# A change to a kernel

A Trainium2 kernel in Tile for eight cores. Each change is traced through the code before it is run; then its result is given, and at the end why.

## The inputs

From the reference program:

~~~python
D_MODEL = 1024
BATCH = 1
SEQ = 512
DEPTH = 1
N_FOURIER_GROUPS = 4
FOURIER_GROUP_DIM = 128
FOURIER_WIDTH = N_FOURIER_GROUPS * FOURIER_GROUP_DIM
DIL_PATTERNS = ((128, 1), (512, 4), (2048, 16))
N_DIL_GROUPS = 3
HEADS_PER_DIL_GROUP = 4
DIL_HEAD_DIM = 64
DIL_HEADS = N_DIL_GROUPS * HEADS_PER_DIL_GROUP
DIL_WIDTH = DIL_HEADS * DIL_HEAD_DIM
DIL_OUT_WIDTH = HEADS_PER_DIL_GROUP * DIL_HEAD_DIM
MEM_LEN = 256
MEM_HEADS = 4
MEM_HEAD_DIM = 128
MEM_WIDTH = MEM_HEADS * MEM_HEAD_DIM
N_BRANCHES = 3
COL_A_END = FOURIER_WIDTH
COL_B_END = COL_A_END + 3 * DIL_WIDTH
COL_C_END = COL_B_END + MEM_WIDTH
COL_TOTAL = COL_C_END + N_BRANCHES * D_MODEL
REL_BUCKETS = 32
REL_MAX_DIST = 1024
PEER_HEADS = 8
PEER_KEYS = 128
PEER_EXPERTS = PEER_KEYS * PEER_KEYS
PEER_QUERY_DIM = 128
PEER_HALF = PEER_QUERY_DIM // 2
PEER_TOPK = 16
PEER_CHUNK = 128
ALPHA = (2.0 * DEPTH) ** 0.25
BETA = (8.0 * DEPTH) ** -0.25
LN_EPS = 1e-5
NEG_INF = -1e30
_drawn_inputs = setup_float32
def setup_float32(seed: int = 0) -> dict:
    key = jax.random.key(0)
    ks = jax.random.split(key, 24)
    f32 = jnp.float32
    def nrm(k, shape, scale):
        return jax.random.normal(k, shape, f32) * scale
    return {
        "x": nrm(ks[0], (BATCH, SEQ, D_MODEL), 1.0),
        "mem": nrm(ks[1], (BATCH, MEM_LEN, D_MODEL), 1.0),
        "rel_bias": nrm(ks[2], (REL_BUCKETS, DIL_HEADS), 0.5),
        "ln0_g": 1.0 + nrm(ks[3], (D_MODEL,), 0.02),
        "ln0_b": nrm(ks[4], (D_MODEL,), 0.02),
        "w_in": nrm(ks[5], (DEPTH, D_MODEL, COL_TOTAL), D_MODEL ** -0.5),
        "b_in": nrm(ks[6], (DEPTH, COL_TOTAL), 0.02),
        "w_a": nrm(ks[7], (DEPTH, FOURIER_WIDTH, D_MODEL), FOURIER_WIDTH ** -0.5),
        "w_b": nrm(ks[8], (DEPTH, DIL_OUT_WIDTH, D_MODEL), DIL_OUT_WIDTH ** -0.5),
        "w_c": nrm(ks[9], (DEPTH, MEM_WIDTH, D_MODEL), MEM_WIDTH ** -0.5),
        "w_mem_kv": nrm(ks[10], (DEPTH, D_MODEL, 2 * MEM_WIDTH), D_MODEL ** -0.5),
        "w_o": nrm(ks[11], (DEPTH, D_MODEL, D_MODEL), BETA * D_MODEL ** -0.5),
        "ln1_g": 1.0 + nrm(ks[12], (DEPTH, D_MODEL), 0.02),
        "ln1_b": nrm(ks[13], (DEPTH, D_MODEL), 0.02),
        "w_pq": nrm(ks[14], (DEPTH, D_MODEL, PEER_HEADS * PEER_QUERY_DIM), D_MODEL ** -0.5),
        "sub_keys1": nrm(ks[15], (DEPTH, PEER_KEYS, PEER_HALF), PEER_HALF ** -0.5),
        "sub_keys2": nrm(ks[16], (DEPTH, PEER_KEYS, PEER_HALF), PEER_HALF ** -0.5),
        "u_tab": nrm(ks[17], (DEPTH, PEER_EXPERTS, D_MODEL), D_MODEL ** -0.5),
        "v_tab": nrm(ks[18], (DEPTH, PEER_EXPERTS, D_MODEL), BETA),
        "ln2_g": 1.0 + nrm(ks[19], (DEPTH, D_MODEL), 0.02),
        "ln2_b": nrm(ks[20], (DEPTH, D_MODEL), 0.02),
    }
def setup_float32(seed=0):
    import zlib
    import numpy as np
    out = dict(_drawn_inputs(seed))
    spreads = {}
    factors = {'b_in': 3.191, 'ln2_g': 2.836, 'ln2_b': 2.949}
    for name, (base, spread) in spreads.items():
        noise = np.random.default_rng([zlib.crc32(name.encode()), seed]).standard_normal(out[name].shape)
        drawn = base * np.exp(spread * noise) if base else spread * noise
        out[name] = __import__('jax').numpy.asarray(drawn.astype(out[name].dtype))
    for name, factor in factors.items():
        out[name] = (out[name] * factor).astype(out[name].dtype)
    return out
def setup_inputs():
    return {k: jnp.asarray(v).astype(jnp.bfloat16) for k, v in setup_float32(0).items()}
~~~

## The kernel

This version passes the check below. Parts that the changes do not touch are left out, as marked.

~~~python
import math
import numpy as np
import ml_dtypes
import concourse.bass as bass
import concourse.tile as tile
from concourse import mybir, masks
BF = mybir.dt.bfloat16
F32 = mybir.dt.float32
U32 = mybir.dt.uint32
AF = mybir.ActivationFunctionType
ALU = mybir.AluOpType
AX = mybir.AxisListType
P = 128
ALPHA = 2.0 ** 0.25
EPS = 1e-5
GROUPS = [list(range(8))]
def input_shard_spec():
    ax = ("core_a", "core_b", "hbm")
    return {"u_tab": (None, ax, None), "v_tab": (None, ax, None)}
def _bucket(rel):
    half, max_exact = 16, 8
    ret = np.where(rel > 0, half, 0)
    n = np.abs(rel)
    nf = np.maximum(n, 1).astype(np.float32)
    large = max_exact + (
        np.log(nf / np.float32(max_exact)) / np.float32(math.log(1024 / max_exact)) * np.float32(half - max_exact)
    ).astype(np.int32)
    large = np.minimum(large, half - 1)
    return ret + np.where(n < max_exact, n, large)
def _onehot_table():
    t = np.zeros((33, 9, 256), np.float32)
    D = np.arange(256) - 127
# ... lines 33 to 49 left out
def _dft_seq():
    out = np.zeros((2, 128, 4, 2, 256), np.float64)
    pos = np.arange(512)
    tok = 4 * (pos % 128) + pos // 128
    for h in range(2):
        cols = tok[h * 256:(h + 1) * 256]
        for r in range(4):
            rows = tok[r * 128:(r + 1) * 128]
            ang = 2 * np.pi * ((rows[:, None] * cols[None, :]) % 512) / 512
            out[h, :, r, 0] = np.cos(ang) / math.sqrt(512)
            out[h, :, r, 1] = -np.sin(ang) / math.sqrt(512)
    return out.reshape(2, 128, 2048).astype(ml_dtypes.bfloat16)
def _const_bf():
    c = np.zeros((128, 640), np.float64)
    c[:, 0:128] = np.eye(128)
    c[:, 128:256] = np.arange(128)[None, :]
    a = np.arange(128)
    ang = 2 * np.pi * ((a[:, None] * a[None, :]) % 128) / 128
    c[:, 256:384] = np.cos(ang) / math.sqrt(128)
    c[:, 384:512] = np.sin(ang) / math.sqrt(128)
    c[:, 512:640] = np.eye(128)[::-1]
    return c.astype(ml_dtypes.bfloat16)
def kernel(tc, ins, outs):
    nc = tc.nc
    out = outs[0]
    PE, DVE, ACT, POOL, SP = nc.tensor, nc.vector, nc.scalar, nc.gpsimd, nc.sync
# ... lines 76 to 86 left out
    with es:
        per = es.enter_context(tc.sbuf_pool(name="per", bufs=1))
# ... lines 89 to 91 left out
        ps = es.enter_context(tc.psum_pool(name="ps", bufs=1))
        dram = es.enter_context(tc.tile_pool(name="dram", bufs=1, space=bass.MemoryType.DRAM))
        early_cm = tc.sbuf_pool(name="early", bufs=1)
        early = early_cm.__enter__()
        es.enter_context(tc.manual_schedule())
        def mm(shape=(P, 512), dt=F32, name="mm", bufs=4):
            return ps.tile(list(shape), dt, name=name, tag=name, bufs=bufs)
        def tpt():
            return mm([P, 1024], BF, "tp", 2)
        def a2a(outap, inap, **kw):
            with tc.collective(replica_groups=GROUPS, shared_outs=[outap], sems=1) as cc:
                (recv,) = cc.sems
                inc = cc.remote_dma_broadcast_einops(outap, inap, remote_sem=recv, **kw)
                cc.wait_inc(recv, inc, acquire=[outap])
        xr = x.rearrange("(i r) d -> r i d", r=4)
        xt = [early.tile([P, 1024], BF, name="xt%d" % r) for r in range(4)]
        for r in range(4):
            SP.dma_start(out=xt[r][:], in_=xr[r, :, :])
        cb = per.tile([P, 640], BF, name="cb")
        oht = early.tile([33, 9 * 256], BF, name="oht", tag="s1")
        ACT.dma_start(out=cb[:], in_=cbd[:, :])
        ACT.dma_start(out=oht[:], in_=ohd[:, :])
        ident = cb[:, 0:128]
# ... lines 115 to 117 left out
        rw = early.tile([32, P], BF, name="rw")
        rw2 = early.tile([32, P], BF, name="rw2")
        relb = early.tile([33, 3], BF, name="relb")
        mhalf = per.tile([P, 1], F32, name="mhalf")
        onesf = per.tile([P, P], F32, name="onesf")
        onesb = per.tile([P, P], BF, name="onesb")
        keys = per.tile([P, 2, P], BF, name="keys")
        POOL.memset(rw[:], 0.0)
        POOL.memset(relb[:], 1.0)
        POOL.memset(mhalf[:], -0.5)
        with nc.allow_non_contiguous_dma(reason="small bias columns"):
            POOL.dma_start(out=relb[0:32, :], in_=ins["rel_bias"][:, :].rearrange("b (g j) -> b g j", g=3)[:, :, bass.ds(u, 1)].rearrange("b g j -> b (g j)"))
        POOL.dma_start(out=rw[0:8, :], in_=ins["ln0_g"][:].rearrange("(k p) -> k p", p=P))
        POOL.dma_start(out=rw[8:16, :], in_=ins["ln0_b"][:].rearrange("(k p) -> k p", p=P))
        POOL.dma_start(out=rw[16:17, :], in_=b_in[0:512].rearrange("(g c) -> g c", g=4)[bass.ds(u, 1), :])
        POOL.dma_start(out=rw[17:18, :], in_=b_in[2816:3328].rearrange("(g c) -> g c", g=4)[bass.ds(u, 1), :])
        POOL.dma_start(out=rw[18:21, :], in_=b_in[3328:6400].rearrange("(s b c) -> s b c", b=3, s=8)[bass.ds(pid, 1), :, :].rearrange("s b c -> (s b) c"))
        POOL.dma_start(out=rw[21:30, 0:64], in_=b_in[512:2816].rearrange("(g j c) -> g j c", g=9, j=4)[:, bass.ds(u, 1), :].rearrange("g j c -> (g j) c"))
        memt = early.tile([P, 2, 1024], BF, name="memt")
        SP.dma_start(out=memt[:], in_=ins["mem"][0, :, :].rearrange("(m p) d -> p m d", p=P))
        wB = early.tile([P, 8, 9, 64], BF, name="wB")
        w_in_k = w_in.rearrange("(k p) c -> k p c", p=P)
        for k in range(8):
            src = w_in_k[k, :, 512:2816].rearrange("p (g j c) -> p g j c", g=9, j=4)[:, :, bass.ds(u, 1), :]
            SP.dma_start(out=wB[:, k, :, :], in_=src.rearrange("p g j c -> p g (j c)"))
        xo = early.tile([64, 1024], BF, name="xo")
        xs = x.rearrange("(a i r) d -> r a i d", a=2, r=4)
        SP.dma_start(out=xo[:], in_=xs[bass.ds(pid // 2, 1), bass.ds(pid % 2, 1), :, :].rearrange("r a i d -> (r a i) d"))
        wA = early.tile([P, 8, P], BF, name="wA")
        SP.dma_start(out=wA[:], in_=w_in[:, 0:512].rearrange("(k p) (g c) -> p k g c", p=P, g=4)[:, :, bass.ds(u, 1), :].rearrange("p k g c -> p k (g c)"))
        wC = early.tile([P, 8, P], BF, name="wC")
        SP.dma_start(out=wC[:], in_=w_in[:, 2816:3328].rearrange("(k p) (g c) -> p k g c", p=P, g=4)[:, :, bass.ds(u, 1), :].rearrange("p k g c -> p k (g c)"))
        wkv = early.tile([P, 8, 2, P], BF, name="wkv")
        wkv_src = ins["w_mem_kv"][0, :, :].rearrange("(k p) (s g c) -> p k s g c", p=P, s=2, g=4)
        for s in range(2):
            SP.dma_start(out=wkv[:, :, s, :], in_=wkv_src[:, :, s, bass.ds(u, 1), :].rearrange("p k g c -> p k (g c)"))
        def rstd(dst, ve, n=P):
            POOL.tensor_tensor(out=dst, in0=ve, in1=mhalf[0:n, :], op=ALU.pow)
        def bn(src, n, name):
            st = early.tile([P, 2, 6], F32, name=name + "st", bufs=3)
            for c in range(2):
                DVE.bn_stats(st[0:n, c, :], src[:, c * 512:(c + 1) * 512])
            mv = early.tile([P, 2], F32, name=name + "mv", bufs=3)
            DVE.bn_aggr(mv[0:n, :], st[0:n, :, :].rearrange("p a b -> p (a b)"))
            DVE.tensor_scalar_add(mv[0:n, 1:2], mv[0:n, 1:2], EPS)
            return mv
        acc = early.tile([P, 4], F32, name="acc")
        junk = early.tile([P, 1024], BF, name="junk")
        rsx = [early.tile([P, 1], F32, name="rsx%d" % r) for r in range(4)]
        bank = [mm([P, 1024], BF, "mm", 4) for _ in range(4)]
        btab = early.tile([18, P], BF, name="btab")
        def astats(j, r):
            ACT.activation(junk[:], xt[r][:], AF.Identity, accum_out=acc[:, 2 * j:2 * j + 1])
            ACT.activation(junk[:], xt[r][:], AF.Square, accum_out=acc[:, 2 * j + 1:2 * j + 2])
        def table():
            pb = mm([P, 1024], F32, "sc", 1)
            for c in range(18):
                g = 0 if c < 14 else (1 if c < 16 else 2)
                PE.matmul(pb[:, c:c + 1], oht[:, c * P:(c + 1) * P], relb[:, g:g + 1], start=True, stop=True)
            b18 = early.tile([P, 18], BF, name="b18")
            ACT.copy(b18[:], pb[:, 0:18])
            tp = tpt()
            PE.transpose(tp[0:18, 0:P], b18[:], ident)
            ACT.copy(btab[:], tp[0:18, 0:P])
        def norm(r, mean):
            if mean is not None:
                DVE.tensor_scalar(xt[r][:], xt[r][:], mean, rsx[r][:], ALU.subtract, ALU.mult)
            for k in range(8):
                PE.transpose(bank[k // 2][:, (k % 2) * 512 + r * P:(k % 2) * 512 + (r + 1) * P], xt[r][:, k * P:(k + 1) * P], ident)
        mean13 = {}
        def mstats(j, r):
            mean13[r] = early.tile([P, 1], F32, name="mean%d" % r)
            DVE.tensor_scalar_mul(mean13[r][:], acc[:, 2 * j:2 * j + 1], 1.0 / 1024.0)
            msq = early.tile([P, 1], F32, name="msq%d" % r)
            DVE.tensor_scalar(msq[:], mean13[r][:], mean13[r][:], EPS, ALU.mult, ALU.subtract)
            vv = early.tile([P, 1], F32, name="vv%d" % r)
            DVE.scalar_tensor_tensor(out=vv[:], in0=acc[:, 2 * j + 1:2 * j + 2], scalar=1.0 / 1024.0, in1=msq[:], op0=ALU.mult, op1=ALU.subtract)
            rstd(rsx[r][:], vv[:])
        mv0 = bn(xt[0], P, "l0")
        rstd(rsx[0][:], mv0[:, 1:2])
        astats(0, 1)
        table()
        mv2 = bn(xt[2], P, "l0")
        rstd(rsx[2][:], mv2[:, 1:2])
        norm(0, mv0[:, 0:1])
        mstats(0, 1)
        norm(2, mv2[:, 0:1])
        nb1 = early.tile([P, 1], F32, name="nb1")
        DVE.scalar_tensor_tensor(out=nb1[:], in0=mean13[1][:], scalar=-1.0, in1=rsx[1][:], op0=ALU.mult, op1=ALU.mult)
        ACT.activation(xt[1][:], xt[1][:], AF.Identity, bias=nb1[:], scale=rsx[1][:])
        mv3 = bn(xt[3], P, "l0")
        rstd(rsx[3][:], mv3[:, 1:2])
        norm(1, None)
        memT = early.tile([P, 8, 256], BF, name="memT", tag="s1")
        mtp = []
        for k2 in range(2):
            tp = tpt()
            for kk in range(4):
                for m in range(2):
                    k = k2 * 4 + kk
                    PE.transpose(tp[:, kk * 256 + m * P:kk * 256 + (m + 1) * P], memt[:, m, k * P:(k + 1) * P], ident)
            mtp.append(tp)
        pt = mm([P, 2048], BF, "sc", 1)
        PE.transpose(pt[:, 0:32], rw[:, :], ident[0:32, 0:32])
        norm(3, mv3[:, 0:1])
        cols = per.tile([P, 32], F32, name="cols")
        ACT.copy(cols[:], pt[:, 0:32])
        h0T = early.tile([P, 8, 512], BF, name="h0T")
        for k in range(8):
            src = bank[k // 2][:, (k % 2) * 512:(k % 2 + 1) * 512]
            if k // 2 % 2 == 0:
                ACT.activation(h0T[:, k, :], src, AF.Identity, bias=cols[:, 8 + k:9 + k], scale=cols[:, k:k + 1])
            else:
                DVE.tensor_scalar(h0T[:, k, :], src, cols[:, k:k + 1], cols[:, 8 + k:9 + k], ALU.mult, ALU.add)
        hQ = early.tile([P, 8, 256], BF, name="hQ")
        DVE.tensor_copy(out=hQ[:], in_=h0T[:].rearrange("p k (h c) -> p k h c", h=2)[:, :, bass.ds(half, 1), :].rearrange("p k h c -> p k (h c)"))
        bAf, bCf = cols[:, 16:17], cols[:, 17:18]
        bBf = cols[:, 21:30]
        bscr = dram.tile([18, P], BF, name="bscr")
        SP.dma_start(out=bscr[:, :], in_=btab[:])
        dft = early.tile([P, 4, 2, 256], BF, name="dft")
        SP.dma_start(out=dft[:].rearrange("p r s c -> p (r s c)"), in_=dftd[bass.ds(half, 1), :, :].rearrange("o p f -> p (o f)"))
        flat = bscr[:, :].rearrange("a b -> (a b)")
        B0 = early.tile([P, 2, 4, P], BF, name="B0")
        B12 = early.tile([P, 2, P], BF, name="B12")
        def hankel(start, m):
            v = flat[bass.ds(start, m * 256)].rearrange("(t c) -> t c", c=256)[:, 0:P]
            v = v.unsqueeze(0).to_broadcast([P, m, P])
            pairs = [list(e) for e in v.ap]
            pairs[0] = [1, P]
            return bass.AP(v.tensor, v.offset, pairs)
        for l in range(2):
            SP.dma_start(out=B0[:, l, :, :], in_=hankel((3 - l - 2 * half) * 256, 4))
        SP.dma_start(out=B12[:], in_=hankel(7 * 256, 2))
        bV = early.tile([P, 3, 64], BF, name="bV")
        SP.dma_start(out=bV[:], in_=b_in[2048:2816].rearrange("(g j c) -> g j c", g=3, j=4)[:, bass.ds(u, 1), :].rearrange("g j c -> g (j c)").partition_broadcast(P))
        wG = early.tile([P, 8, 384], BF, name="wG")
# ... lines 255 to 259 left out
        wa = mid.tile([P, 4, 1024], BF, name="wa")
        wc = mid.tile([P, 4, 1024], BF, name="wc")
        wb = mid.tile([P, 2, 1024], BF, name="wb")
# ... lines 263 to 266 left out
        SP.dma_start(out=keys[:, 0, 0:64], in_=ins["sub_keys1"][0, :, :])
        SP.dma_start(out=keys[:, 1, 64:128], in_=ins["sub_keys2"][0, :, :])
        for i in range(3):
            uraws[i] = per.tile([P, 1024], BF, name="uraw", bufs=6)
            SP.dma_start(out=uraws[i][:], in_=ur[i, :, :])
        wo = mid.tile([P, 8, 1024], BF, name="wo")
        def wload(ks):
            for k in ks:
                SP.dma_start(out=wo[:, k, :], in_=ins["w_o"][0, k * P:(k + 1) * P, :])
        bGh = early.tile([P, 3], F32, name="bGh")
# ... lines 277 to 282 left out
        osend = early.tile([P, 8, 3, 64], BF, name="osend")
        POOL.memset(osend[:], 0.0)
        POOL.tensor_scalar_mul(bGh[:], cols[:, 18:21], 0.5)
        identf = per.tile([P, P], F32, name="identf")
        DVE.tensor_copy(out=identf[:], in_=ident)
        mvo = bn(xo, 64, "lo")
        rso = early.tile([P, 1], F32, name="rso")
        rstd(rso[0:64, :], mvo[0:64, 1:2], 64)
        xor = early.tile([64, 1024], F32, name="xor")
        DVE.tensor_scalar(xor[:], xo[:], mvo[0:64, 0:1], rso[0:64, :], ALU.subtract, ALU.mult)
        xresT = per.tile([P, 8, 64], F32, name="xresT")
        ga0 = early.tile([P, 16], F32, name="ga0")
        DVE.tensor_scalar_mul(ga0[:], cols[:, 0:16], ALPHA)
        def residual():
            pxo = mm()
            for k in range(8):
                PE.transpose(pxo[:, k * 64:(k + 1) * 64], xor[:, k * P:(k + 1) * P], identf[0:64, 0:64])
            DVE.tensor_tensor(out=xresT[:], in0=pxo[:].rearrange("p (k t) -> p k t", k=8), in1=ga0[:, 0:8].unsqueeze(2).to_broadcast([P, 8, 64]), op=ALU.mult)
            DVE.tensor_tensor(out=xresT[:], in0=xresT[:], in1=ga0[:, 8:16].unsqueeze(2).to_broadcast([P, 8, 64]), op=ALU.add)
        def proj(lhs, rhs, n_out, n):
            pz = mm()
            for k in range(8):
                PE.matmul(pz[0:n_out, 0:n], lhs(k), rhs(k), start=(k == 0), stop=(k == 7))
            return pz
        full = lambda k: h0T[:, k, :]
        own = lambda k: hQ[:, k, :]
        wBf = wB[:].rearrange("p k g c -> p k (g c)")
        k0T = early.tile([64, 512], BF, name="k0T")
        zAT = early.tile([P, 512], BF, name="zAT")
        pz = mm([P, 1024], F32, "sc", 1)
        for k in range(8):
            PE.matmul(pz[0:64, 0:512], wBf[:, k, 192:256], h0T[:, k, :], start=(k == 0), stop=(k == 7))
            PE.matmul(pz[:, 512:1024], wA[:, k, :], h0T[:, k, :], start=(k == 0), stop=(k == 7))
        ACT.activation(k0T[:], pz[0:64, 0:512], AF.Identity, bias=bBf[0:64, 3:4])
        ACT.activation(zAT[:], pz[:, 512:1024], AF.Identity, bias=bAf)
        qT = early.tile([64, 3, 256], BF, name="qT")
        pz = proj(lambda k: wBf[:, k, 0:64], own, 64, 256)
        DVE.tensor_scalar(qT[:, 0, :], pz[0:64, 0:256], bBf[0:64, 0:1], 0.125, ALU.add, ALU.mult)
        pz = proj(lambda k: wBf[:, k, 64:192], own, 128, 256)
        DVE.tensor_scalar(qT[:, 1, :], pz[0:64, 0:256], bBf[0:64, 1:2], 0.125, ALU.add, ALU.mult)
        DVE.tensor_scalar(qT[:, 2, :], pz[64:128, 0:256], bBf[0:64, 2:3], 0.125, ALU.add, ALU.mult)
        kT = early.tile([64, 2, 256], BF, name="kT")
        pz = proj(lambda k: wBf[:, k, 256:384], own, 128, 256)
        ACT.activation(kT[:, 0, :], pz[0:64, 0:256], AF.Identity, bias=bBf[0:64, 4:5])
        ACT.activation(kT[:, 1, :], pz[64:128, 0:256], AF.Identity, bias=bBf[0:64, 5:6])
        def scoreB(l):
            sc = mm([P, 1024], F32, "sc", 1)
            cl = slice(l * P, (l + 1) * P)
            PE.matmul(sc[:, 0:512], anti, B0[:, l, :, :].rearrange("p m c -> p (m c)"), start=True, stop=False)
            PE.matmul(sc[:, 512:768], anti, B12[:].rearrange("p g c -> p (g c)"), start=True, stop=False)
            PE.matmul(sc[:, 0:512], qT[:, 0, cl], k0T[:, :], start=False, stop=True)
            for g in range(2):
                PE.matmul(sc[:, 512 + g * P:640 + g * P], qT[:, 1 + g, cl], kT[:, g, cl], start=False, stop=(g == 1))
            nm = early.tile([P, 1], F32, name="nm", bufs=2)
            DVE.tensor_reduce(out=nm[:], in_=sc[:, 0:768], axis=AX.X, op=ALU.max, negate=True)
            pe = early.tile([P, 768], BF, name="pe", bufs=2)
            den = early.tile([P, 1], F32, name="den", bufs=2)
            ACT.activation(pe[:], sc[:, 0:768], AF.Exp, bias=nm[:], accum_out=den[:])
            return pe, den
        def normB(pe, den):
            rd = early.tile([P, 1], F32, name="rd", bufs=2)
            DVE.reciprocal(rd[:], den[:])
            DVE.tensor_scalar_mul(pe[:], pe[:], rd[:])
            return pe
        cscale = 128.0 ** -0.5
        def scoreC():
            scc = mm()
            for l in range(2):
                PE.matmul(scc[:, l * 256:(l + 1) * 256], qcT[:, l * P:(l + 1) * P], KcT[:, :], start=True, stop=True)
            nms = early.tile([P, 2], F32, name="nms")
            DVE.tensor_reduce(out=nms[:], in_=scc[:].rearrange("p (l m) -> p l m", l=2), axis=AX.X, op=ALU.max, negate=True)
            DVE.tensor_scalar_mul(nms[:], nms[:], cscale)
            pe = early.tile([P, 2, 256], BF, name="pec")
            den = early.tile([P, 2], F32, name="denc")
            for l in range(2):
                ACT.activation(pe[:, l, :], scc[:, l * 256:(l + 1) * 256], AF.Exp, bias=nms[:, l:l + 1], scale=cscale, accum_out=den[:, l:l + 1])
            return pe, den
        def normC(pe, den):
            rd = early.tile([P, 2], F32, name="rdc")
            DVE.reciprocal(rd[:], den[:])
            for l in range(2):
                DVE.tensor_scalar_mul(pe[:, l, :], pe[:, l, :], rd[:, l:l + 1])
        V0 = early.tile([P, 4, 64], BF, name="V0")
        V12 = early.tile([P, 2, 2, 64], BF, name="V12")
        Vc = early.tile([P, 2, P], BF, name="Vc")
        KcT = early.tile([P, 256], BF, name="KcT")
        qcT = early.tile([P, 256], BF, name="qcT")
        for k2 in range(2):
            ACT.copy(memT[:, k2 * 4:(k2 + 1) * 4, :].rearrange("p k c -> p (k c)"), mtp[k2][:])
        eB0 = scoreB(0)
        peB = [normB(*eB0)]
        pk = proj(lambda k: wkv[:, k, 0, :], lambda k: memT[:, k, :], 128, 256)
        ACT.copy(KcT[:], pk[:, 0:256])
        pz = proj(lambda k: wC[:, k, :], own, 128, 256)
        ACT.activation(qcT[:], pz[:, 0:256], AF.Identity, bias=bCf)
        pv = mm()
        for r in range(4):
            for k in range(8):
                PE.matmul(pv[:, r * 64:(r + 1) * 64], h0T[:, k, r * P:(r + 1) * P], wBf[:, k, 384:448], start=(k == 0), stop=(k == 7))
        DVE.tensor_tensor(out=V0[:], in0=pv[:, 0:256].rearrange("p (r c) -> p r c", r=4), in1=bV[:, 0:1, :].to_broadcast([P, 4, 64]), op=ALU.add)
        peC, denC = scoreC()
        eB1 = scoreB(1)
        normC(peC, denC)
        pv = mm()
        for l in range(2):
            for k in range(8):
                PE.matmul(pv[:, l * P:(l + 1) * P], hQ[:, k, l * P:(l + 1) * P], wBf[:, k, 448:576], start=(k == 0), stop=(k == 7))
        DVE.tensor_tensor(out=V12[:], in0=pv[:, 0:256].rearrange("p (l g c) -> p l g c", l=2, g=2), in1=bV[:, 1:3, :].unsqueeze(1).to_broadcast([P, 2, 2, 64]), op=ALU.add)
        pk = mm()
        for m in range(2):
            for k in range(8):
                PE.matmul(pk[:, m * P:(m + 1) * P], memT[:, k, m * P:(m + 1) * P], wkv[:, k, 1, :], start=(k == 0), stop=(k == 7))
        ACT.copy(Vc[:].rearrange("p m c -> p (m c)"), pk[:, 0:256])
        gsend = early.tile([P, 8, 3, 64], BF, name="gsend")
        def gate(b):
            pz = proj(lambda k: wG[:, k, b * P:(b + 1) * P], full, 128, 512)
            gt = early.tile([P, 512], BF, name="gt", bufs=2)
            ACT.activation(gt[:], pz[:], AF.Tanh, bias=bGh[:, b:b + 1], scale=0.5)
            DVE.tensor_scalar(gsend[:, :, b, :], gt[:].rearrange("p (s t) -> p s t", s=8), 0.5, 0.5, ALU.mult, ALU.add)
        PQ = early.tile([P, 4, 256], BF, name="PQ")
        def pvB(l):
            tp = tpt()
            for m in range(6):
                PE.transpose(tp[:, m * P:(m + 1) * P], peB[l][:, m * P:(m + 1) * P], ident)
            pT = early.tile([P, 6, P], BF, name="pT", bufs=2)
            DVE.tensor_copy(out=pT[:].rearrange("p m c -> p (m c)"), in_=tp[:, 0:768])
            return pT
        def pvB2(l, pT):
            po = mm()
            for m in range(6):
                vv = V0[:, m, :] if m < 4 else V12[:, l, m - 4, :]
                PE.matmul(po[0:64, 0:P], vv, pT[:, m, :], start=(m == 0), stop=(m == 5))
            for hh in range(2):
                DVE.tensor_copy(out=osend[0:64, hh * 4 + l * 2:hh * 4 + l * 2 + 2, 2, :], in_=po[0:64, 0:P].rearrange("p (a t) -> p a t", a=2))
        def pvC(l):
            tp = tpt()
            for m in range(2):
                PE.transpose(tp[:, m * P:(m + 1) * P], peC[:, l, m * P:(m + 1) * P], ident)
            pT = early.tile([P, 2, P], BF, name="pTc", bufs=2)
            ACT.copy(pT[:].rearrange("p m c -> p (m c)"), tp[:, 0:256])
            return pT
        def pvC2(l, pT):
            po = mm()
            for m in range(2):
                PE.matmul(po[:, 0:P], Vc[:, m, :], pT[:, m, :], start=(m == 0), stop=(m == 1))
            for hh in range(2):
                ACT.copy(osend[:, hh * 4 + l * 2:hh * 4 + l * 2 + 2, 1, :], po[:, 0:P].rearrange("p (a t) -> p a t", a=2))
# ... lines 430 to 450 left out
        orecv = per.tile([P, 8, 192], BF, name="orecv")
        grecv = per.tile([P, 24, 64], BF, name="grecv")
        a2a(orecv[:], osend[:].rearrange("p s b t -> p s (b t)"), rearrange="R p S f -> S p R f")
        gate(0)
        residual()
        gate(1)
        gate(2)
        osel = per.tile([P, 4, 2, 64], BF, name="osel")
        oselb = per.tile([P, 2, 64], BF, name="oselb")
        ov = orecv[:].rearrange("p (h u) f -> p h u f", h=2)
        DVE.tensor_copy(out=osel[:].rearrange("p u b t -> p u (b t)"), in_=ov[:, bass.ds(half, 1), :, 0:128].rearrange("p h u f -> p (h u) f"))
        ovb = orecv[0:64, :, 128:192].rearrange("p (h u e) f -> p h u e f", h=2, e=2)
        for e in range(2):
            DVE.tensor_copy(out=oselb[e * 64:(e + 1) * 64, :, :], in_=ovb[:, bass.ds(half, 1), :, e, :].rearrange("p h u f -> p (h u) f"))
        a2a(grecv[:].rearrange("p (s b) t -> p s (b t)", s=8), gsend[:].rearrange("p s b t -> p s (b t)"), rearrange="R p S f -> S p R f")
        ACT.copy(wo[0:1, 6, 0:1], cb[0:1, 0:1])
        wload(range(6, 8))
        for i in range(3, 6):
            uraws[i] = per.tile([P, 1024], BF, name="uraw", bufs=6)
            SP.dma_start(out=uraws[i][:], in_=ur[i, :, :])
        wpq = mid.tile([P, 8, 1024], BF, name="wpq")
        for k in range(8):
            SP.dma_start(out=wpq[:, k, :], in_=ins["w_pq"][0, k * P:(k + 1) * P, :])
        dsq = per.tile([1, 1], F32, name="dsq")
        ACT.activation(dsq[:], cb[0:1, 0:1], AF.Sqrt)
        UT = big.tile([P, 16, 8, P], BF, name="UT")
        def utrans(i):
            tp = tpt()
            for k in range(8):
                PE.transpose(tp[:, k * P:(k + 1) * P], uraws[i][:, k * P:(k + 1) * P], ident)
            if i in (1, 4):
                DVE.tensor_copy(out=UT[:, i, :, :].rearrange("p k c -> p (k c)"), in_=tp[:])
            else:
                ACT.copy(UT[:, i, :, :].rearrange("p k c -> p (k c)"), tp[:])
        early_cm.__exit__(None, None, None)
        late = es.enter_context(tc.sbuf_pool(name="late", bufs=1, reuse_waits="tile"))
        msum = []
        for b, w in enumerate((wa, wc, wb)):
            nu = 4 if b < 2 else 2
            py = mm()
            for dt in range(8):
                for uu in range(nu):
# ... lines 493 to 495 left out
            yb = late.tile([P, 8, 64], BF, name="yb%d" % b, tag="g2", bufs=8)
            ACT.copy(yb[:].rearrange("p k t -> p (k t)"), py[:])
            DVE.tensor_tensor(out=yb[:], in0=yb[:], in1=gb, op=ALU.mult)
            msum.append(yb)
            if b == 1:
                DVE.tensor_tensor(out=msum[0][:], in0=msum[0][:], in1=msum[1][:], op=ALU.add)
        mT = late.tile([P, 8, 64], BF, name="mT")
        DVE.tensor_tensor(out=mT[:], in0=msum[0][:], in1=msum[2][:], op=ALU.add)
        tp = tpt()
        KBD = per.tile([P, 256], BF, name="KBD")
        for s in range(2):
            PE.transpose(tp[:, s * P:(s + 1) * P], keys[:, s, :], ident)
        PE.transpose(tp[:, 256:288], rw2[:, :], ident[0:32, 0:32])
        DVE.tensor_copy(out=KBD[:], in_=tp[:, 0:256])
        c2 = per.tile([P, 32], F32, name="c2")
        DVE.tensor_copy(out=c2[:], in_=tp[:, 256:288])
        for i in range(3):
            utrans(i)
        pmo = mm()
        for k in range(8):
            for ko in range(8):
                PE.matmul(pmo[:, ko * 64:(ko + 1) * 64], wo[:, k, ko * P:(ko + 1) * P], mT[:, k, :], start=(k == 0 and ko == 0), stop=(k == 7 and ko == 7))
        def uload(i, gate=False):
            uraws[i] = per.tile([P, 1024], BF, name="uraw", bufs=6)
            if gate:
                DVE.tensor_copy(out=uraws[i][0:1, 0:1], in_=hhl[0:1, 0, 0, 0:1])
            SP.dma_start(out=uraws[i][:], in_=ur[i, :, :])
        def bk(ap, n):
            return ap.unsqueeze(1).to_broadcast([P, 8, n])
        def bt(ap, n):
            return ap.unsqueeze(2).to_broadcast([P, 8, n])
        xs2 = late.tile([P, 2, 8, 64], F32, name="xs2", tag="k4")
        DVE.tensor_tensor(out=xs2[:, 0, :, :], in0=pmo[:].rearrange("p (k t) -> p k t", k=8), in1=xresT[:], op=ALU.add)
        xsb = late.tile([P, 8, 2, 64], BF, name="xsb", tag="g2", bufs=8)
        ACT.activation(xsb[:, :, 1, :], xs2[:, 0, :, :], AF.Square)
        DVE.tensor_copy(out=xsb[:, :, 0, :], in_=xs2[:, 0, :, :])
# ... lines 532 to 536 left out
        msq = late.tile([P, 64], F32, name="msq")
        ACT.activation(msq[:], mean, AF.Square)
        var = late.tile([P, 64], F32, name="var")
        DVE.scalar_tensor_tensor(out=var[:], in0=pst[:, 64:128], scalar=EPS, in1=msq[:], op0=ALU.add, op1=ALU.subtract)
        rs = late.tile([P, 64], F32, name="rs")
        ACT.activation(rs[:], var[:], AF.Sqrt)
        DVE.tensor_tensor(out=x1, in0=x1, in1=bk(mean, 64), op=ALU.subtract)
        DVE.reciprocal(rs[:], rs[:])
        DVE.tensor_tensor(out=x1, in0=x1, in1=bt(c2[:, 0:8], 64), op=ALU.mult)
        h1T = late.tile([P, 8, 64], F32, name="h1T", tag="g2", bufs=8)
        DVE.tensor_tensor(out=x1, in0=x1, in1=bk(rs[:], 64), op=ALU.mult)
        hhl = late.tile([P, 2, 8, 64], BF, name="hhl")
        DVE.tensor_tensor(out=hhl[:, 0, :, :], in0=x1, in1=bt(c2[:, 8:16], 64), op=ALU.add)
        DVE.tensor_tensor(out=h1T[:], in0=x1, in1=bt(c2[:, 8:16], 64), op=ALU.add)
        DVE.tensor_tensor(out=hhl[:, 1, :, :], in0=h1T[:], in1=hhl[:, 0, :, :], op=ALU.subtract)
        for i in range(3, 6):
            utrans(i)
        for i in range(6, 10):
            uload(i, i == 6)
        h1f = late.tile([P, 8, 512], BF, name="h1f")
        a2a(h1f[:], hhl[:, 0, :, :].rearrange("p k t -> p (k t)"), repeat="R p f -> S p R f")
        resf = late.tile([P, 8, 64], F32, name="resf", tag="g2", bufs=8)
        POOL.tensor_scalar_mul(resf[:], h1T[:], ALPHA)
        reshl = late.tile([P, 2, 8, 64], BF, name="reshl")
        POOL.tensor_copy(out=reshl[:, 0, :, :], in_=resf[:])
        POOL.tensor_tensor(out=reshl[:, 1, :, :], in0=resf[:], in1=reshl[:, 0, :, :], op=ALU.subtract)
        iota16 = late.tile([P, P, 16], BF, name="iota16", tag="k4")
        POOL.tensor_copy(out=iota16[:], in_=iota.unsqueeze(2).to_broadcast([P, P, 16]))
        iota64 = late.tile([P, 16, 64], BF, name="iota64")
# ... lines 566 to 571 left out
        qhi = late.tile([P, 512], BF, name="qhi")
        ACT.copy(qhi[:], pq[:])
        qlo = late.tile([P, 512], BF, name="qlo")
        DVE.tensor_tensor(out=qlo[:], in0=pq[:], in1=qhi[:], op=ALU.subtract)
        acts = [late.tile([P, 8, 8, 64], BF, name="act%d" % z) for z in range(2)]
        act = lambda i: acts[i // 8][:, i % 8, :, :].rearrange("p r t -> p (r t)")
        h1v = h1f[:].rearrange("p r (k t) -> p r k t", k=8)
        def ux(i):
            pu = mm()
            for k in range(8):
                PE.matmul(pu[:].rearrange("p (r t) -> p r t", r=8), UT[:, i, k, :], h1v[:, :, k, :], start=(k == 0), stop=(k == 7))
            ACT.activation(act(i), pu[:], AF.Gelu)
        def uxt(i):
            ux(i)
            if i + 6 < 16:
                utrans(i + 6)
            if i + 12 < 16:
                uload(i + 12)
# ... lines 590 to 593 left out
        for hh in range(4):
# ... lines 595 to 600 left out
            sct = late.tile([P, 256], F32, name="sct%d" % hh)
# ... lines 602 to 605 left out
        Vt = late.tile([P, 16, 1024], BF, name="Vt")
        vr = ins["v_tab"][0, :, :].rearrange("(i j) d -> j i d", j=P)
        def vload(i):
            SP.dma_start(out=Vt[:, i, :], in_=vr[:, i, :])
# ... lines 610 to 618 left out
        vals = late.tile([P, 4, 2, 16], F32, name="vals")
        idx = late.tile([P, 4, 2, 16], U32, name="idx")
        def top16(rows, wname, w):
            wks = [late.tile([P, w], F32, name=wname, bufs=2) for _ in rows]
            for (v, ix, sv) in rows:
                DVE.max(out=v[:, 0:8], in_=sv)
            for (v, ix, sv), wk in zip(rows, wks):
                DVE.match_replace(out=wk[:], in_to_replace=v[:, 0:8], in_values=sv, imm_value=-3e38)
            for (v, ix, sv), wk in zip(rows, wks):
                DVE.max_index(out=ix[:, 0:8], in_max=v[:, 0:8], in_values=sv)
            for (v, ix, sv), wk in zip(rows, wks):
                DVE.max(out=v[:, 8:16], in_=wk[:])
            for (v, ix, sv), wk in zip(rows, wks):
                DVE.max_index(out=ix[:, 8:16], in_max=v[:, 8:16], in_values=wk[:])
        for hh in range(4):
            top16([(vals[:, hh, s, :], idx[:, hh, s, :], scs[hh][:, s * P:(s + 1) * P]) for s in range(2)], "wk", P)
        idf = late.tile([P, 2, 16, 4], BF, name="idf")
        DVE.tensor_copy(out=idf[:], in_=idx[:].rearrange("p h s a -> p s a h"))
        cand = late2.tile([P, 4, 80], F32, name="cand")
        for (p0, a0, na, nb) in ((0, 0, 2, 16), (32, 2, 2, 8), (48, 4, 4, 4), (64, 8, 8, 2)):
            DVE.tensor_tensor(out=cand[:, :, p0:p0 + na * nb].rearrange("p h (a b) -> p h a b", a=na), in0=vals[:, :, 0, a0:a0 + na].unsqueeze(3).to_broadcast([P, 4, na, nb]), in1=vals[:, :, 1, 0:nb].unsqueeze(2).to_broadcast([P, 4, na, nb]), op=ALU.add)
        top = late.tile([P, 4, 16], F32, name="top")
        ic = late.tile([P, 4, 16], U32, name="ic")
        for hp in range(2):
            top16([(top[:, hh, :], ic[:, hh, :], cand[:, hh, :]) for hh in (2 * hp, 2 * hp + 1)], "wk2", 80)
        lists = late.tile([P, 3, 64], BF, name="lists")
        ex = late.tile([P, 4, 16], F32, name="ex")
# ... lines 646 to 650 left out
        dec = late2.tile([P, 4, 64], U32, name="dec")
        ab = late2.tile([P, 2, 64], U32, name="ab")
        DVE.tensor_single_scalar(dec[:, 0, :], icf, 4, ALU.logical_shift_right)
        DVE.tensor_scalar(dec[:, 1, :], icf, 15, 16, ALU.bitwise_and, ALU.bitwise_or)
        DVE.tensor_tensor(out=dec[:, 2, :], in0=dec[:, 1, :], in1=dec[:, 0, :], op=ALU.logical_shift_left)
        DVE.tensor_single_scalar(ab[:, 0, :], dec[:, 2, :], 5, ALU.logical_shift_right)
        DVE.tensor_single_scalar(dec[:, 3, :], dec[:, 2, :], 31, ALU.bitwise_and)
        DVE.tensor_tensor(out=dec[:, 1, :], in0=dec[:, 3, :], in1=dec[:, 0, :], op=ALU.logical_shift_right)
        DVE.tensor_single_scalar(ab[:, 1, :], dec[:, 1, :], 15, ALU.bitwise_and)
        abf = late.tile([P, 2, 16, 4], BF, name="abf")
        DVE.tensor_copy(out=abf[:], in_=ab[:].rearrange("p s (h k) -> p s k h", h=4))
        ohl = [late.tile([P, 16, 64], BF, name="oh", tag="g2", bufs=8) for _ in range(2)]
# ... lines 663 to 672 left out
        sm = late.tile([P, 4], F32, name="sm")
        DVE.reduce_sum(out=sm[:], in_=ex[:], axis=AX.X)
        DVE.reciprocal(sm[:], sm[:])
        DVE.tensor_tensor(out=lists[:, 2, :].rearrange("p (k h) -> p h k", h=4), in0=ex[:], in1=sm[:].unsqueeze(2).to_broadcast([P, 4, 16]), op=ALU.mult)
        lT = late.tile([P, 3, 64], BF, name="lT")
        tp = tpt()
# ... lines 679 to 682 left out
        DVE.tensor_copy(out=lT[:].rearrange("p f t -> p (f t)"), in_=tp[:, 0:192])
        grs = [late2.tile([P, 8, 16, 16], BF, name="gr%d" % q) for q in range(4)]
        ohs = {}
        def onehots(q):
            ts = slice(q * 16, (q + 1) * 16)
            ohB = late2.tile([P, P, 16], BF, name="ohB", bufs=2)
            DVE.tensor_tensor(out=ohB[:], in0=iota16[:], in1=lT[:, 1, ts].unsqueeze(1).to_broadcast([P, P, 16]), op=ALU.is_equal)
            ohA = late2.tile([P, P, 16], BF, name="ohA", bufs=2)
            DVE.tensor_tensor(out=ohA[:], in0=iota16[:], in1=lT[:, 0, ts].unsqueeze(1).to_broadcast([P, P, 16]), op=ALU.is_equal)
            DVE.tensor_tensor(out=ohA[:], in0=ohA[:], in1=lT[:, 2, ts].unsqueeze(1).to_broadcast([P, P, 16]), op=ALU.mult)
            ohs[q] = (ohB, ohA)
        def gmat(q):
            ohB, ohA = ohs[q]
            gs = late2.tile([P, 8, 16, 16], BF, name="gs", bufs=2)
            for t4 in range(4):
                gp = mm()
                for tt in range(4):
                    t = t4 * 4 + tt
                    PE.matmul(gp[:, tt * P:(tt + 1) * P], ohB[:, :, t], ohA[:, :, t], start=True, stop=True)
                o = gs[:].rearrange("p s i t -> p t (s i)")[:, t4 * 4:(t4 + 1) * 4, :]
                ACT.copy(o, gp[:].rearrange("p (t e) -> p t e", t=4))
            a2a(grs[q][:].rearrange("p r i t -> p r (i t)"), gs[:].rearrange("p r i t -> p r (i t)"), rearrange="R p S f -> S p R f")
        gas = {}
        def gamul(q, z):
            if z == 0:
                gas[q] = [late2.tile([P, 8, 8, 16], BF, name="ga%d" % y, bufs=2) for y in range(2)]
            DVE.tensor_tensor(out=gas[q][z][:], in0=acts[z][:, :, :, q * 16:(q + 1) * 16], in1=grs[q][:].rearrange("p r i t -> p i r t")[:, z * 8:(z + 1) * 8], op=ALU.mult)
# ... lines 710 to 728 left out
        def vpart(q, d0):
            py = mm()
            for d in range(2):
                for i in range(16):
                    PE.matmul(py[:, d * P:(d + 1) * P], Vt[:, i, (d0 + d) * P:(d0 + d + 1) * P], gas[q][i // 8][:, i % 8, :, :].rearrange("p r t -> p (r t)"), start=(i == 0), stop=(i == 15))
            if d0 == 0:
                yss[q] = late.tile([P, 8, 8, 16], BF, name="ys", tag="g2", bufs=8)
            o = yss[q][:, :, d0:d0 + 2, :].rearrange("p s d t -> p d s t")
            v = py[:, 0:256].rearrange("p (d s t) -> p d s t", d=2, s=8)
            (ACT.copy if d0 % 4 == 0 else DVE.tensor_copy)(o, v)
        def ysend(q):
            yrs[q] = late.tile([P, 8, 128], BF, name="yr", tag="g2", bufs=8)
            a2a(yrs[q][:], yss[q][:].rearrange("p s d t -> p s (d t)"), rearrange="R p S f -> S p R f")
        reds = {}
        def reduce1(q):
            pr = mm([P, 1024], F32, "sc", 1)
            acc = pr[:, 0:128]
            for j in range(2):
                PE.matmul(acc.rearrange("p (d t) -> p d t", d=8), ident, reshl[:, j, :, q * 16:(q + 1) * 16], start=(j == 0), stop=False)
            for r in range(8):
                PE.matmul(acc, ident, yrs[q][:, r, :], start=False, stop=(r == 7))
            x2b = late.tile([P, 8, 2, 16], BF, name="x2b", bufs=2)
            ACT.activation(x2b[:, :, 1, :], acc.rearrange("p (d t) -> p d t", d=8), AF.Square)
            DVE.tensor_copy(out=x2b[:, :, 0, :], in_=acc.rearrange("p (d t) -> p d t", d=8))
            reds[q] = (pr, x2b)
        def reduce2(q):
# ... lines 755 to 758 left out
            msq = late.tile([P, 16], F32, name="msq2", bufs=2)
            ACT.activation(msq[:], st[:, 0:16], AF.Square)
            var = late.tile([P, 16], F32, name="var2", bufs=2)
            DVE.scalar_tensor_tensor(out=var[:], in0=st[:, 16:32], scalar=EPS, in1=msq[:], op0=ALU.add, op1=ALU.subtract)
            rs = late.tile([P, 16], F32, name="rs2", bufs=2)
            ACT.activation(rs[:], var[:], AF.Sqrt)
            x2c = late.tile([P, 8, 16], F32, name="x2c", bufs=2)
# ... lines 766 to 770 left out
            o2 = late.tile([P, 8, 16], BF, name="o2", bufs=2)
            DVE.tensor_tensor(out=o2[:], in0=x2c[:], in1=bt(c2[:, 24:32], 16), op=ALU.add)
            o2s[q] = o2
        def ogather(q):
            orow = late.tile([16, 1024], BF, name="orow", tag="g2", bufs=8)
            for z in range(2):
                tp = tpt()
                for d in range(4):
                    PE.transpose(tp[0:16, d * P:(d + 1) * P], o2s[q][:, z * 4 + d, :], ident)
                (ACT.copy if z else DVE.tensor_copy)(orow[:, z * 512:(z + 1) * 512], tp[0:16, 0:512])
            oalls[q] = late.tile([P, 1024], BF, name="oall", tag="g2", bufs=8)
            a2a(oalls[q][:], orow[:], repeat="R t f -> S (R t) f")
        dst = out[0, :, :].rearrange("(a i r) d -> r a i d", a=2, r=4)
        def outp(q):
            for r in range(4):
                (SP if r % 2 == 0 or q < 3 else ACT).dma_start(out=dst[r, :, q * 16:(q + 1) * 16, :], in_=oalls[q][r * 32:(r + 1) * 32, :])
# ... lines 787 to 807 left out
~~~

## The check

Each version is built for the chip and then run in the instruction-level simulator with its race detector on. The run must end, and the outputs must be finite and agree with the reference within bounds. A version can fail by a data race, a semaphore race, a deadlock, NaN or inf, wrong values, a read of memory that it has not written, or a refusal by the build. The simulator fills memory that was never written with NaN and refuses most reads of bytes that still belong to an earlier tile. Tile gives a tile its slot at its first write; tiles of one tag take their slots in the order in which the code first writes them, while other ready work may be reordered; a deadlock over slots is found when the kernel is built.

## Change 1, to the kernel above

~~~diff
--- before.py
+++ after.py
@@ -133,8 +133,6 @@
         POOL.dma_start(out=rw[17:18, :], in_=b_in[2816:3328].rearrange("(g c) -> g c", g=4)[bass.ds(u, 1), :])
         POOL.dma_start(out=rw[18:21, :], in_=b_in[3328:6400].rearrange("(s b c) -> s b c", b=3, s=8)[bass.ds(pid, 1), :, :].rearrange("s b c -> (s b) c"))
         POOL.dma_start(out=rw[21:30, 0:64], in_=b_in[512:2816].rearrange("(g j c) -> g j c", g=9, j=4)[:, bass.ds(u, 1), :].rearrange("g j c -> (g j) c"))
-        memt = early.tile([P, 2, 1024], BF, name="memt")
-        SP.dma_start(out=memt[:], in_=ins["mem"][0, :, :].rearrange("(m p) d -> p m d", p=P))
         wB = early.tile([P, 8, 9, 64], BF, name="wB")
         w_in_k = w_in.rearrange("(k p) c -> k p c", p=P)
         for k in range(8):
@@ -147,6 +145,8 @@
         SP.dma_start(out=wA[:], in_=w_in[:, 0:512].rearrange("(k p) (g c) -> p k g c", p=P, g=4)[:, :, bass.ds(u, 1), :].rearrange("p k g c -> p k (g c)"))
         wC = early.tile([P, 8, P], BF, name="wC")
         SP.dma_start(out=wC[:], in_=w_in[:, 2816:3328].rearrange("(k p) (g c) -> p k g c", p=P, g=4)[:, :, bass.ds(u, 1), :].rearrange("p k g c -> p k (g c)"))
+        memt = early.tile([P, 2, 1024], BF, name="memt")
+        SP.dma_start(out=memt[:], in_=ins["mem"][0, :, :].rearrange("(m p) d -> p m d", p=P))
         wkv = early.tile([P, 8, 2, P], BF, name="wkv")
         wkv_src = ins["w_mem_kv"][0, :, :].rearrange("(k p) (s g c) -> p k s g c", p=P, s=2, g=4)
         for s in range(2):
@@ -196,30 +196,17 @@
         mv0 = bn(xt[0], P, "l0")
         rstd(rsx[0][:], mv0[:, 1:2])
         astats(0, 1)
-        table()
+        astats(1, 3)
         mv2 = bn(xt[2], P, "l0")
         rstd(rsx[2][:], mv2[:, 1:2])
         norm(0, mv0[:, 0:1])
         mstats(0, 1)
         norm(2, mv2[:, 0:1])
-        nb1 = early.tile([P, 1], F32, name="nb1")
-        DVE.scalar_tensor_tensor(out=nb1[:], in0=mean13[1][:], scalar=-1.0, in1=rsx[1][:], op0=ALU.mult, op1=ALU.mult)
-        ACT.activation(xt[1][:], xt[1][:], AF.Identity, bias=nb1[:], scale=rsx[1][:])
-        mv3 = bn(xt[3], P, "l0")
-        rstd(rsx[3][:], mv3[:, 1:2])
-        norm(1, None)
-        memT = early.tile([P, 8, 256], BF, name="memT", tag="s1")
-        mtp = []
-        for k2 in range(2):
-            tp = tpt()
-            for kk in range(4):
-                for m in range(2):
-                    k = k2 * 4 + kk
-                    PE.transpose(tp[:, kk * 256 + m * P:kk * 256 + (m + 1) * P], memt[:, m, k * P:(k + 1) * P], ident)
-            mtp.append(tp)
+        norm(1, mean13[1][:])
+        mstats(1, 3)
         pt = mm([P, 2048], BF, "sc", 1)
         PE.transpose(pt[:, 0:32], rw[:, :], ident[0:32, 0:32])
-        norm(3, mv3[:, 0:1])
+        norm(3, mean13[3][:])
         cols = per.tile([P, 32], F32, name="cols")
         ACT.copy(cols[:], pt[:, 0:32])
         h0T = early.tile([P, 8, 512], BF, name="h0T")
@@ -233,6 +220,7 @@
         DVE.tensor_copy(out=hQ[:], in_=h0T[:].rearrange("p k (h c) -> p k h c", h=2)[:, :, bass.ds(half, 1), :].rearrange("p k h c -> p k (h c)"))
         bAf, bCf = cols[:, 16:17], cols[:, 17:18]
         bBf = cols[:, 21:30]
+        table()
         bscr = dram.tile([18, P], BF, name="bscr")
         SP.dma_start(out=bscr[:, :], in_=btab[:])
         dft = early.tile([P, 4, 2, 256], BF, name="dft")
@@ -309,12 +297,14 @@
         wBf = wB[:].rearrange("p k g c -> p k (g c)")
         k0T = early.tile([64, 512], BF, name="k0T")
         zAT = early.tile([P, 512], BF, name="zAT")
+        V0 = early.tile([P, 4, 64], BF, name="V0")
         pz = mm([P, 1024], F32, "sc", 1)
         for k in range(8):
             PE.matmul(pz[0:64, 0:512], wBf[:, k, 192:256], h0T[:, k, :], start=(k == 0), stop=(k == 7))
-            PE.matmul(pz[:, 512:1024], wA[:, k, :], h0T[:, k, :], start=(k == 0), stop=(k == 7))
+            for r in range(4):
+                PE.matmul(pz[:, 512 + r * 64:576 + r * 64], h0T[:, k, r * P:(r + 1) * P], wBf[:, k, 384:448], start=(k == 0 and r == 0), stop=(k == 7 and r == 3))
         ACT.activation(k0T[:], pz[0:64, 0:512], AF.Identity, bias=bBf[0:64, 3:4])
-        ACT.activation(zAT[:], pz[:, 512:1024], AF.Identity, bias=bAf)
+        pzv = pz
         qT = early.tile([64, 3, 256], BF, name="qT")
         pz = proj(lambda k: wBf[:, k, 0:64], own, 64, 256)
         DVE.tensor_scalar(qT[:, 0, :], pz[0:64, 0:256], bBf[0:64, 0:1], 0.125, ALU.add, ALU.mult)
@@ -325,6 +315,9 @@
         pz = proj(lambda k: wBf[:, k, 256:384], own, 128, 256)
         ACT.activation(kT[:, 0, :], pz[0:64, 0:256], AF.Identity, bias=bBf[0:64, 4:5])
         ACT.activation(kT[:, 1, :], pz[64:128, 0:256], AF.Identity, bias=bBf[0:64, 5:6])
+        pz = proj(lambda k: wA[:, k, :], full, 128, 512)
+        ACT.activation(zAT[:], pz[:], AF.Identity, bias=bAf)
+        DVE.tensor_tensor(out=V0[:], in0=pzv[:, 512:768].rearrange("p (r c) -> p r c", r=4), in1=bV[:, 0:1, :].to_broadcast([P, 4, 64]), op=ALU.add)
         def scoreB(l):
             sc = mm([P, 1024], F32, "sc", 1)
             cl = slice(l * P, (l + 1) * P)
@@ -362,24 +355,24 @@
             DVE.reciprocal(rd[:], den[:])
             for l in range(2):
                 DVE.tensor_scalar_mul(pe[:, l, :], pe[:, l, :], rd[:, l:l + 1])
-        V0 = early.tile([P, 4, 64], BF, name="V0")
         V12 = early.tile([P, 2, 2, 64], BF, name="V12")
         Vc = early.tile([P, 2, P], BF, name="Vc")
         KcT = early.tile([P, 256], BF, name="KcT")
         qcT = early.tile([P, 256], BF, name="qcT")
+        memT = early.tile([P, 8, 256], BF, name="memT", tag="s1")
         for k2 in range(2):
-            ACT.copy(memT[:, k2 * 4:(k2 + 1) * 4, :].rearrange("p k c -> p (k c)"), mtp[k2][:])
+            tp = tpt()
+            for kk in range(4):
+                for m in range(2):
+                    k = k2 * 4 + kk
+                    PE.transpose(tp[:, kk * 256 + m * P:kk * 256 + (m + 1) * P], memt[:, m, k * P:(k + 1) * P], ident)
+            ACT.copy(memT[:, k2 * 4:(k2 + 1) * 4, :].rearrange("p k c -> p (k c)"), tp[:])
         eB0 = scoreB(0)
         peB = [normB(*eB0)]
         pk = proj(lambda k: wkv[:, k, 0, :], lambda k: memT[:, k, :], 128, 256)
         ACT.copy(KcT[:], pk[:, 0:256])
         pz = proj(lambda k: wC[:, k, :], own, 128, 256)
         ACT.activation(qcT[:], pz[:, 0:256], AF.Identity, bias=bCf)
-        pv = mm()
-        for r in range(4):
-            for k in range(8):
-                PE.matmul(pv[:, r * 64:(r + 1) * 64], h0T[:, k, r * P:(r + 1) * P], wBf[:, k, 384:448], start=(k == 0), stop=(k == 7))
-        DVE.tensor_tensor(out=V0[:], in0=pv[:, 0:256].rearrange("p (r c) -> p r c", r=4), in1=bV[:, 0:1, :].to_broadcast([P, 4, 64]), op=ALU.add)
         peC, denC = scoreC()
         eB1 = scoreB(1)
         normC(peC, denC)
@@ -454,7 +447,6 @@
         gate(0)
         residual()
         gate(1)
-        gate(2)
         osel = per.tile([P, 4, 2, 64], BF, name="osel")
         oselb = per.tile([P, 2, 64], BF, name="oselb")
         ov = orecv[:].rearrange("p (h u) f -> p h u f", h=2)
@@ -462,6 +454,7 @@
         ovb = orecv[0:64, :, 128:192].rearrange("p (h u e) f -> p h u e f", h=2, e=2)
         for e in range(2):
             DVE.tensor_copy(out=oselb[e * 64:(e + 1) * 64, :, :], in_=ovb[:, bass.ds(half, 1), :, e, :].rearrange("p h u f -> p (h u) f"))
+        gate(2)
         a2a(grecv[:].rearrange("p (s b) t -> p s (b t)", s=8), gsend[:].rearrange("p s b t -> p s (b t)"), rearrange="R p S f -> S p R f")
         ACT.copy(wo[0:1, 6, 0:1], cb[0:1, 0:1])
         wload(range(6, 8))
@@ -478,7 +471,7 @@
             tp = tpt()
             for k in range(8):
                 PE.transpose(tp[:, k * P:(k + 1) * P], uraws[i][:, k * P:(k + 1) * P], ident)
-            if i in (1, 4):
+            if i in (1, 3, 5):
                 DVE.tensor_copy(out=UT[:, i, :, :].rearrange("p k c -> p (k c)"), in_=tp[:])
             else:
                 ACT.copy(UT[:, i, :, :].rearrange("p k c -> p (k c)"), tp[:])
@@ -501,6 +494,8 @@
                 DVE.tensor_tensor(out=msum[0][:], in0=msum[0][:], in1=msum[1][:], op=ALU.add)
         mT = late.tile([P, 8, 64], BF, name="mT")
         DVE.tensor_tensor(out=mT[:], in0=msum[0][:], in1=msum[2][:], op=ALU.add)
+        utrans(0)
+        utrans(1)
         tp = tpt()
         KBD = per.tile([P, 256], BF, name="KBD")
         for s in range(2):
@@ -509,8 +504,6 @@
         DVE.tensor_copy(out=KBD[:], in_=tp[:, 0:256])
         c2 = per.tile([P, 32], F32, name="c2")
         DVE.tensor_copy(out=c2[:], in_=tp[:, 256:288])
-        for i in range(3):
-            utrans(i)
         pmo = mm()
         for k in range(8):
             for ko in range(8):
@@ -549,7 +542,7 @@
         DVE.tensor_tensor(out=hhl[:, 0, :, :], in0=x1, in1=bt(c2[:, 8:16], 64), op=ALU.add)
         DVE.tensor_tensor(out=h1T[:], in0=x1, in1=bt(c2[:, 8:16], 64), op=ALU.add)
         DVE.tensor_tensor(out=hhl[:, 1, :, :], in0=h1T[:], in1=hhl[:, 0, :, :], op=ALU.subtract)
-        for i in range(3, 6):
+        for i in range(2, 6):
             utrans(i)
         for i in range(6, 10):
             uload(i, i == 6)
~~~

### Trace

1. The hunks, in order.
 - H1/H2: the `memt` tile and its SP DMA move after `wC`; pool `early`, same size.
 - H3: `table()` and the `memT` transposes leave the head. `astats(1, 3)` and `mstats(1, 3)` replace `bn(xt[3])`. `norm(1, mean13[1][:])` replaces the ACT form with `nb1`. Touches `acc`, `junk`, `rsx`, tags "sc" and "tp".
 - H4: `table()` now runs after `hQ`, before `bscr`.
 - H5: the V0 projection joins the k0T loop in the second bank of the "sc" tile; `pzv = pz`.
 - H6: zAT gets its own `proj`; V0 is added from `pzv`.
 - H7: `memT` is transposed and copied just before `scoreB(0)`; the old V0 block goes.
 - H8: `gate(2)` moves behind `osel`/`oselb`.
 - H9: `utrans` copies on DVE for i in (1, 3, 5).
 - H10/H11: `utrans(0)`, `utrans(1)` go before the KBD `tp`; `utrans(2)` joins `range(2, 6)`.

2. H1/H2. `memt` is written by one DMA and first read by the transposes in H7, much later in the code. Name and shape are the same, and no SP entry between its old and new places reads it. Closed.

3. H3, statistics. `astats(1, 3)` writes `acc[:, 2:3]` and `acc[:, 3:4]`; `acc` is [P, 4], so both fit. `mstats(1, 3)` reads exactly those two columns. msq = mean·mean − EPS, and vv = sumsq/1024 − msq = var + EPS; `rstd` then writes `rsx[3]`. `norm(3, mean13[3][:])` reads `mean13[3]` and `rsx[3]`, both written under those names first. For r=1, `mstats(0, 1)` precedes `norm(1, ...)`, which subtracts the mean and multiplies by `rsx[1]`; the old bias −mean·rs with scale rs gave the same value.

4. H3, ordering. Can DVE overwrite `xt[1]` in place while ACT still reads it for `Square`? The DVE op needs `rsx[1]`, which needs `acc[:, 1:2]`, the accumulator of that very read. The same chain holds for `xt[3]`. `junk` is rewritten on ACT alone, four times, with no reader. The four `bank` tiles receive the transposes for r = 0, 2, 1, 3, filling every 128-column span of each 512-column half: k=0 at 0..511, k=1 at 512..1023. Both halves are complete before h0T is read.

5. H3/H4, slots of "sc" (one slot, two banks). Old order: pb, pt, pz. New order: `pt`, `pb`, `pz`, then `sc` of scoreB. `pt` is released by `ACT.copy(cols[:], pt[:, 0:32])`, which stands before `table()` in code. `pb` is released by `ACT.copy(b18[:], pb[:, 0:18])`, which needs only PE's 18 matmuls. `pz` then takes the slot. Every holder is freed by work issued earlier than the next writer, so no cycle appears.

6. H4, who reads `btab`? The `bscr` DMA follows `table()` immediately, so the bytes have been written. SP now stalls there until ACT makes `btab`. That needs `oht` (ACT queue), `relb` (POOL queue) and, through the queue order, h0T, which needs xt and `rw`. All those loads stand ahead of `bscr` on SP or on other queues. Nothing behind `bscr` on SP is needed by `table()`. Is `oht` still intact? It shares "s1" with `memT`, whose first write is the H7 copy, after the 18 matmuls in code order. Size: oht 9·256·2 = 4608 bytes, memT 4096.

7. H5, accumulation bits. `pz` is [P, 1024] F32, 4096 bytes: columns 0..511 bank 0, 512..1023 bank 1. k=0: the k0T matmul starts in bank 0. In bank 1, r=0 has start=True, clearing the bits of the bank in all four quadrants, then writes columns 512..575. r=1 writes 576..639 without start: the bits are clear, so it overwrites; r=2 and r=3 likewise, up to 767. k=1: r=0 finds its bits set and adds. k=7: the last adds; stop only at r=3, and the Trainium skill says in its PSUM page that the last flag has no observable effect. Would starting per r have been needed? No: a start at r=1 would have cleared r=0's bits; using one start with disjoint columns is the safe idiom. Bank 0's start at k=0 does not reach bank 1.

8. H5, operands. lhsT `h0T[:, k, r*P:(r+1)*P]` is 128×128, rhs `wBf[:, k, 384:448]` is 128×64, as in the removed block. 384/64 = 6 is the first V group, and r lands where `rearrange("p (r c) -> p r c", r=4)` of 512:768 expects it. Columns 768..1023 are never written this time; is anything reading them? The only reads are `pz[0:64, 0:512]` and `pzv[:, 512:768]`. Not read.

9. H6. `pz` is rebound by several `proj` calls, but `pzv` keeps the tile object. `full`, `proj` and `wA` are defined or loaded earlier. The V0 add has one PSUM and one SBUF input on DVE, which is legal. `bV` comes from SP after B12; DVE waits for it, and SP needs nothing from that DVE point on to reach `bV`. scoreB(0) needs the "sc" slot and so waits for the V0 add, which stands ahead of it in code. Bank 0 read by ACT for k0T while PE finishes r=1..3 in bank 1 concerns different banks.

10. H7. "tp" has two slots: `table()` took one, freed by the `btab` copy. k2=0 and k2=1 each fill a tile, 8 transposes × 128 columns = 1024, and are copied by ACT before `proj` reads `memT`. Formerly `mtp` held both slots through the head, which would have blocked `table()` in its new place; that hold is gone. V0's first use is `pvB2`, later. `mtp` and `nb1` have no printed reader left.

11. H8. Does DVE waiting on `orecv` before `gate(2)` close a cycle among cores? `orecv` arrives from every core's `osend`, sent before `gate(0)`; no `osend` depends on gate 2. `gt` has two slots: gate(2) reuses the one gate(0)'s DVE op has read. The second `a2a` follows `gate(2)`, so all three b columns of `gsend` are written first, and the exchange order is the same on all cores.

12. H9–H11. uraw has 6 slots. uload(6) takes slot 0, read by `utrans(0)`; uload 7, 8, 9 take slots 1, 2, 3, freed by `utrans(1)`, `(2)`, `(3)`, all earlier in code. "tp" sequence: utrans 0, utrans 1, KBD, utrans 2, 3, 4, 5. KBD waits for ACT's UT[0] copy, utrans(2) for DVE's UT[1] copy, with each copy ahead of its waiter. Every i in 0..5 is still transposed once, and `ux` comes after. Where `big` is opened is left out, but UT's first write is still after the early pool's exit.

13. Space: new `mean3`, `msq3`, `vv3`, minus `nb1`; a few tiny tiles. Lines 430–450, between the pv helpers and `orecv`, are left out; they read zAT, which is still written ahead of them.

14. Weighing. No fault was found. The riskiest access is the interleaved V0 accumulation in bank 1; `start=(k == 0 and r == 0)` with disjoint columns closes it, and the held `pzv` is freed ahead of scoreB(0). The forecast is that the version passes.

Verdict before the run: it passes the check (chance of passing: 90 in 100).

### Result

The version deadlocked.

~~~text
concourse.bass_interp.DeadlockException: Deadlock detected!
Tile tp_846 (needed by I-848, InstMatmult from kernel.py::502) is waiting for a slot of tag 'tp' (without tag= or offset=, a tile's tag is its name) of pool 'ps' (bufs=2); all of that tag's slots are held by tp_826, tp_836.
If the tiles on a line above must be live at the same time, raise bufs= for their tag or give some of them another tag.
Core 0, ins I-727, BassTilePoolBoundary (release boundary of pool early) from kernel.py::478 deadlocked waiting for instruction I-850, InstMatmult from kernel.py::503 to complete in instruction I-727
Core 0, ins I-727, BassTilePoolBoundary (release boundary of pool early) from kernel.py::478 deadlocked waiting for instruction I-2562, BassTileRelease from test.py::541 to start in instruction I-727
Core 0, ins I-728, BassTilePoolBoundary (alloc boundary of pool late) from kernel.py::479 deadlocked waiting for instruction I-727, BassTilePoolBoundary (release boundary of pool early) from kernel.py::478 to start in instruction I-728
Core 0, ins I-765, InstTensorCopy from kernel.py::490 deadlocked waiting for instruction I-728, BassTilePoolBoundary (alloc boundary of pool late) from kernel.py::479 to complete in instruction I-765
Core 0, ins I-766, InstTensorTensor from kernel.py::491 deadlocked waiting for instruction I-728, BassTilePoolBoundary (alloc boundary of pool late) from kernel.py::479 to complete in instruction I-766
Core 0, ins I-766, InstTensorTensor from kernel.py::491 deadlocked waiting for instruction I-765, InstTensorCopy from kernel.py::490 to complete in instruction I-766
Core 0, ins I-801, InstTensorCopy from kernel.py::490 deadlocked waiting for instruction I-728, BassTilePoolBoundary (alloc boundary of pool late) from kernel.py::479 to complete in instruction I-801
Core 0, ins I-801, InstTensorCopy from kernel.py::490 deadlocked waiting for instruction I-765, InstTensorCopy from kernel.py::490 to start in instruction I-801
[cut]
~~~

## Trying a fix

The message says that `tp_846`, for the `keys` transpose I-848, finds both "tp" slots held by `tp_826` and `tp_836`, the tiles of `utrans(0)` and `utrans(1)`. Their `UT` copies stand on ACT and DVE behind I-765, `ACT.copy(yb...)`, and I-766, which wait for `late` (I-728). `late` waits for the release of `early` (I-727), and that waits for I-850, the transpose of `rw2`, an `early` tile. I-850 follows I-848 into `tp_846`, so the ring closes. The calls `utrans(0)` and `utrans(1)` ahead of `tp = tpt()` set it off. The tail is cut. A repair can let the `rw2` transpose run before both slots depend on `late`. Moving both calls behind the `c2` copy does so without a new tile; `rw2` in `per` would cost space.

~~~diff
--- before.py
+++ after.py
@@ -495,6 +495,4 @@
         mT = late.tile([P, 8, 64], BF, name="mT")
         DVE.tensor_tensor(out=mT[:], in0=msum[0][:], in1=msum[2][:], op=ALU.add)
-        utrans(0)
-        utrans(1)
         tp = tpt()
         KBD = per.tile([P, 256], BF, name="KBD")
@@ -505,4 +503,6 @@
         c2 = per.tile([P, 32], F32, name="c2")
         DVE.tensor_copy(out=c2[:], in_=tp[:, 256:288])
+        utrans(0)
+        utrans(1)
         pmo = mm()
         for k in range(8):
~~~

The `keys` and `rw2` transposes again take a "tp" slot that only finished `early` work held, so `early` is released, `late` opens and the copies drain. `utrans(0)` takes the other slot and `utrans(1)` waits for a slot from the `c2` copy, which precedes its own copy on DVE, or from the `UT` copy of `utrans(0)` on ACT. No space is added. The remaining risk is a fault that this build stop hid, in the moved `table()`, the interleaved V0 sums or a left-out line; none shows in the printed code. Chance of passing: 89 in 100.

The patched version passed the check.

The run confirms that the ring is gone and that no fault hid behind it in this check; the patched version was not run on a chip. The patch cures the fault for the check and adds no order beyond need. It gives up only the placing of `utrans(0)` and `utrans(1)` ahead of the KBD block. Transposing `rw2` into a "tp" tile of its own before `utrans(0)` would be another place to mend, untested.

## Why change 1 failed

The rule comes from the message: the alloc boundary of `late` waits for the release of `early`, which waits for the last reader of an `early` tile. That reader therefore has to get its PSUM slot without any copy queued behind a write to `late`. Before the change the KBD block came ahead of every `utrans`, so its transposes needed no copy queued behind `yb`.

On a chip. The build stops while the instructions are being ordered, so no program exists and nothing reaches a chip.

The trace in hindsight. Step 12 went wrong. It saw that "KBD waits for ACT's UT[0] copy" and closed with "each copy ahead of its waiter". Being earlier in the code was taken as enough; what the copy itself waits for was not followed.

The printed lines to follow were the three `ACT.copy(yb...)` ahead of that copy on ACT, `yb = late.tile(...)` after `early_cm.__exit__(None, None, None)`, and the read of `rw2 = early.tile([32, P], BF, name="rw2")` in the KBD block after that exit.

Step 13 treated the `early` pool only as a sum of bytes, and no step listed the reads of `early` tiles that follow its exit. Step 14's riskiest access, the V0 accumulation, played no part in this failure: the patched version keeps it and passes.

To carry over. When a change puts new tiles of a shared PSUM tag before a block that makes the last read of a closed pool's tile, check whether the engine copies that free those slots are queued behind writes to the pool that reuses the space.
